# Setup stage reordering (position and small loads, angle tables, rope-table wait) and rotated PSUM bank assignment for the Strassen products in the trunk

A Trainium2 kernel in raw Bass, reviewed for correctness before it was run.

## The reference

~~~python
import jax, jax.numpy as jnp
from jax import lax
import numpy as np
D_MODEL = 1024
BATCH = 1
SEQ = 1024
DEPTH = 2
CHUNK = 64
Q_BLOCK = 128
HEAD_DIM = 64
ROT_DIM = HEAD_DIM // 4
ROPE_THETA = 500000.0
EPS = 1e-6
N_FOX_HEADS = 8
N_DSA_HEADS = 8
N_IDX_HEADS = 8
IDX_DIM = 64
TOPK_MAX = 256
FOX_W = N_FOX_HEADS * HEAD_DIM
DSA_W = N_DSA_HEADS * HEAD_DIM
EVEN_SIZES = (FOX_W, FOX_W, FOX_W, N_FOX_HEADS,
              DSA_W, HEAD_DIM, HEAD_DIM,
              N_IDX_HEADS * IDX_DIM, IDX_DIM, N_IDX_HEADS)
EVEN_IN = FOX_W * 3 + N_FOX_HEADS + DSA_W + 2 * HEAD_DIM + N_IDX_HEADS * IDX_DIM + IDX_DIM + N_IDX_HEADS
EVEN_MIX = FOX_W + DSA_W
N_SWA_HEADS = 16
N_SWA_KV = 2
WINDOW = 128
WINDOW_CHUNKS = WINDOW // CHUNK
ODD_SIZES = (N_SWA_HEADS * HEAD_DIM, N_SWA_KV * HEAD_DIM, N_SWA_KV * HEAD_DIM)
ODD_IN = N_SWA_HEADS * HEAD_DIM + 2 * N_SWA_KV * HEAD_DIM
ODD_MIX = N_SWA_HEADS * HEAD_DIM
D_FF = 2816
CONV_W = 3
N_EVEN = (DEPTH + 1) // 2
N_ODD = DEPTH // 2
kernel_name = 'hybrid_fox_dsa_swa_convffn'
F32 = jnp.float32
def rmsnorm(x, g):
    xf = x.astype(F32)
    y = xf * lax.rsqrt(jnp.mean(xf * xf, axis=-1, keepdims=True) + EPS)
    return (y * g.astype(F32)).astype(x.dtype)
def rope_tables(positions):
    inv_freq = ROPE_THETA ** (-jnp.arange(0, ROT_DIM, 2, dtype=F32) / ROT_DIM)
    ang = positions.astype(F32)[..., None] * inv_freq
    return jnp.cos(ang)[:, :, None, :], jnp.sin(ang)[:, :, None, :]
def partial_rope(x, cos, sin):
    half = ROT_DIM // 2
    xf = x.astype(F32)
    x1, x2, rest = xf[..., :half], xf[..., half:ROT_DIM], xf[..., ROT_DIM:]
    out = jnp.concatenate([x1 * cos - x2 * sin, x2 * cos + x1 * sin, rest], axis=-1)
    return out.astype(x.dtype)
def split_cols(t, sizes):
    return jnp.split(t, [int(o) for o in np.cumsum(sizes)[:-1]], axis=-1)
def forgetting_attention(q, k, v, log_f):
    B, S, H, D = q.shape
    nb = S // Q_BLOCK
    cum = jnp.cumsum(log_f.astype(F32), axis=1).transpose(0, 2, 1)
    kpos = jnp.arange(S)
    scale = D ** -0.5
    def block(i):
        start = i * Q_BLOCK
        qb = lax.dynamic_slice_in_dim(q, start, Q_BLOCK, axis=1)
        cq = lax.dynamic_slice_in_dim(cum, start, Q_BLOCK, axis=2)
        qpos = start + jnp.arange(Q_BLOCK)
        s = jnp.einsum('bqhd,bkhd->bhqk', qb, k, preferred_element_type=F32) * scale
        s = s + (cq[..., :, None] - cum[..., None, :])
        s = jnp.where(kpos[None, :] <= qpos[:, None], s, -jnp.inf)
        p = jax.nn.softmax(s, axis=-1)
        return jnp.einsum('bhqk,bkhd->bqhd', p.astype(v.dtype), v)
    out = lax.map(block, jnp.arange(nb))
    return out.transpose(1, 0, 2, 3, 4).reshape(B, S, H * D)
def dsa_attention(q, k, v, qi, ki, wi, topk):
    B, S, H, D = q.shape
    nb = S // Q_BLOCK
    kchunk = jnp.arange(S) // CHUNK
    scale = D ** -0.5
    gather = jax.vmap(lambda t, idx: t[idx])
    def block(i):
        start = i * Q_BLOCK
        qchunk = (start + jnp.arange(Q_BLOCK)) // CHUNK
        admissible = kchunk[None, :] <= qchunk[:, None]
        qb = lax.dynamic_slice_in_dim(q, start, Q_BLOCK, axis=1)
        qib = lax.dynamic_slice_in_dim(qi, start, Q_BLOCK, axis=1)
        wib = lax.dynamic_slice_in_dim(wi, start, Q_BLOCK, axis=1)
        dots = jnp.einsum('bqhd,bkd->bqhk', qib, ki, preferred_element_type=F32)
        iscore = jnp.einsum('bqhk,bqh->bqk', jax.nn.relu(dots), wib.astype(F32))
        iscore = jnp.where(admissible[None], iscore, -jnp.inf)
        _, sel = lax.top_k(iscore, topk)
        valid = (sel // CHUNK) <= qchunk[None, :, None]
        k_sel = gather(k, sel)
        v_sel = gather(v, sel)
        s = jnp.einsum('bqhd,bqkd->bhqk', qb, k_sel, preferred_element_type=F32) * scale
        s = jnp.where(valid[:, None], s, -jnp.inf)
        p = jax.nn.softmax(s, axis=-1)
        return jnp.einsum('bhqk,bqkd->bqhd', p.astype(v.dtype), v_sel)
    out = lax.map(block, jnp.arange(nb))
    return out.transpose(1, 0, 2, 3, 4).reshape(B, S, H * D)
def swa_sink_attention(q, k, v, sinks):
    B, S, Hq, D = q.shape
    Hkv = k.shape[2]
    G = Hq // Hkv
    nc = S // CHUNK
    pad = WINDOW_CHUNKS - 1
    qc = q.reshape(B, nc, CHUNK, Hkv, G, D)
    kpad = jnp.pad(k.reshape(B, nc, CHUNK, Hkv, D), ((0, 0), (pad, 0), (0, 0), (0, 0), (0, 0)))
    vpad = jnp.pad(v.reshape(B, nc, CHUNK, Hkv, D), ((0, 0), (pad, 0), (0, 0), (0, 0), (0, 0)))
    kb = jnp.concatenate([kpad[:, j:j + nc] for j in range(WINDOW_CHUNKS)], axis=2)
    vb = jnp.concatenate([vpad[:, j:j + nc] for j in range(WINDOW_CHUNKS)], axis=2)
    key_chunk = jnp.arange(nc)[:, None] - pad + jnp.arange(WINDOW_CHUNKS * CHUNK)[None, :] // CHUNK
    valid = key_chunk >= 0
    s = jnp.einsum('bcqhgd,bckhd->bchgqk', qc, kb, preferred_element_type=F32) * (D ** -0.5)
    s = jnp.where(valid[None, :, None, None, None, :], s, -jnp.inf)
    sink = sinks.astype(F32).reshape(1, 1, Hkv, G, 1, 1)
    m = jnp.maximum(jnp.max(s, axis=-1, keepdims=True), sink)
    e = jnp.exp(s - m)
    p = e / (jnp.sum(e, axis=-1, keepdims=True) + jnp.exp(sink - m))
    out = jnp.einsum('bchgqk,bckhd->bcqhgd', p.astype(v.dtype), vb)
    return out.reshape(B, S, Hq * D)
def even_mixer(h, w_in, b_forget, w_out, cos, sin, topk):
    B, S, _ = h.shape
    fq, fk, fv, flog, dq, dk, dv, iq, ik, iw = split_cols(h @ w_in, EVEN_SIZES)
    log_f = jax.nn.log_sigmoid((flog + b_forget).astype(F32))
    fox = forgetting_attention(fq.reshape(B, S, N_FOX_HEADS, HEAD_DIM),
                               fk.reshape(B, S, N_FOX_HEADS, HEAD_DIM),
                               fv.reshape(B, S, N_FOX_HEADS, HEAD_DIM), log_f)
    dq = partial_rope(dq.reshape(B, S, N_DSA_HEADS, HEAD_DIM), cos, sin)
    dk = partial_rope(dk[:, :, None, :], cos, sin)[:, :, 0]
    iq = partial_rope(iq.reshape(B, S, N_IDX_HEADS, IDX_DIM), cos, sin)
    ik = partial_rope(ik[:, :, None, :], cos, sin)[:, :, 0]
    iw = iw * (N_IDX_HEADS ** -0.5)
    dsa = dsa_attention(dq, dk, dv, iq, ik, iw, topk)
    return jnp.concatenate([fox, dsa], axis=-1) @ w_out
def odd_mixer(h, w_qkv, sinks, w_out, cos, sin):
    B, S, _ = h.shape
    q, k, v = split_cols(h @ w_qkv, ODD_SIZES)
    q = partial_rope(q.reshape(B, S, N_SWA_HEADS, HEAD_DIM), cos, sin)
    k = partial_rope(k.reshape(B, S, N_SWA_KV, HEAD_DIM), cos, sin)
    v = v.reshape(B, S, N_SWA_KV, HEAD_DIM)
    return swa_sink_attention(q, k, v, sinks) @ w_out
def conv_ffn(h, w_in, conv_w, conv_b, w_out):
    u = h @ w_in
    C = u.shape[-1]
    u = lax.conv_general_dilated(u, conv_w[:, None, :], window_strides=(1,),
                                 padding=[(CONV_W - 1, 0)],
                                 dimension_numbers=('NWC', 'WIO', 'NWC'),
                                 feature_group_count=C) + conv_b
    gate, val = jnp.split(u, 2, axis=-1)
    return (jax.nn.gelu(gate, approximate=True) * val) @ w_out
def setup_inputs(seed: int = 0) -> dict:
    key = jax.random.key(seed)
    ks = jax.random.split(key, 16)
    n = jax.random.normal
    x = n(ks[0], (BATCH, SEQ, D_MODEL), F32)
    positions = (jax.random.randint(ks[1], (BATCH, 1), 0, 4096)
                 + jnp.arange(SEQ)[None, :]).astype(jnp.int32)
    norm_gains = 1.0 + 0.05 * n(ks[2], (DEPTH, 4, D_MODEL), F32)
    even_w_in = n(ks[3], (N_EVEN, D_MODEL, EVEN_IN), F32) * D_MODEL ** -0.5
    even_b_forget = 3.0 + 0.5 * n(ks[4], (N_EVEN, N_FOX_HEADS), F32)
    even_w_out = n(ks[5], (N_EVEN, EVEN_MIX, D_MODEL), F32) * EVEN_MIX ** -0.5
    odd_w_qkv = n(ks[6], (N_ODD, D_MODEL, ODD_IN), F32) * D_MODEL ** -0.5
    odd_sinks = 0.5 * n(ks[7], (N_ODD, N_SWA_HEADS), F32)
    odd_w_out = n(ks[8], (N_ODD, ODD_MIX, D_MODEL), F32) * ODD_MIX ** -0.5
    ffn_w_in = n(ks[9], (DEPTH, D_MODEL, 2 * D_FF), F32) * D_MODEL ** -0.5
    ffn_conv_w = n(ks[10], (DEPTH, CONV_W, 2 * D_FF), F32) * CONV_W ** -0.5
    ffn_conv_b = 0.01 * n(ks[11], (DEPTH, 2 * D_FF), F32)
    ffn_w_out = n(ks[12], (DEPTH, D_FF, D_MODEL), F32) * D_FF ** -0.5
    return {'x': x, 'positions': positions, 'norm_gains': norm_gains,
            'even_w_in': even_w_in, 'even_b_forget': even_b_forget, 'even_w_out': even_w_out,
            'odd_w_qkv': odd_w_qkv, 'odd_sinks': odd_sinks, 'odd_w_out': odd_w_out,
            'ffn_w_in': ffn_w_in, 'ffn_conv_w': ffn_conv_w, 'ffn_conv_b': ffn_conv_b,
            'ffn_w_out': ffn_w_out}
def reference(x, positions, norm_gains, even_w_in, even_b_forget, even_w_out,
              odd_w_qkv, odd_sinks, odd_w_out, ffn_w_in, ffn_conv_w, ffn_conv_b, ffn_w_out):
    S = x.shape[1]
    topk = min(TOPK_MAX, S // 4)
    cos, sin = rope_tables(positions)
    for layer in range(DEPTH):
        g = norm_gains[layer]
        h = rmsnorm(x, g[0])
        if layer % 2 == 0:
            j = layer // 2
            mix = even_mixer(h, even_w_in[j], even_b_forget[j], even_w_out[j], cos, sin, topk)
        else:
            j = layer // 2
            mix = odd_mixer(h, odd_w_qkv[j], odd_sinks[j], odd_w_out[j], cos, sin)
        x = x + rmsnorm(mix, g[1])
        h = rmsnorm(x, g[2])
        x = x + rmsnorm(conv_ffn(h, ffn_w_in[layer], ffn_conv_w[layer], ffn_conv_b[layer],
                                 ffn_w_out[layer]), g[3])
    return x
_drawn_inputs = setup_inputs
def setup_inputs(seed=0):
    import zlib
    import numpy as np
    out = dict(_drawn_inputs(seed))
    spreads = {}
    factors = {'odd_sinks': 8.0, 'ffn_conv_b': 4.343}
    for name, (base, spread) in spreads.items():
        noise = np.random.default_rng([zlib.crc32(name.encode()), seed]).standard_normal(out[name].shape)
        drawn = base * np.exp(spread * noise) if base else spread * noise
        out[name] = __import__('jax').numpy.asarray(drawn.astype(out[name].dtype))
    for name, factor in factors.items():
        out[name] = (out[name] * factor).astype(out[name].dtype)
    return out
~~~

## The kernel before

This version passed the check below.

Parts that the change does not touch are left out, as marked.

~~~python
from contextlib import ExitStack
import numpy as np
import concourse.bass as bass
from concourse import mybir
F32 = mybir.dt.float32
F32R = mybir.dt.float32r
BF16 = mybir.dt.bfloat16
I32 = mybir.dt.int32
U32 = mybir.dt.uint32
ALU = mybir.AluOpType
ACT = mybir.ActivationFunctionType
AX = mybir.AxisListType
P = 128
T = 1024
D = 1024
KT = D // P
TB = T // P
HALF = 512
HD = 64
CHUNK = 64
ROT = HD // 4
ROPE_THETA = 500000.0
EPS = 1e-6
TOPK = 256
NH = 8
DFF = 2816
FT = DFF // P
NGROUP = FT // 2
BIG = 1e30
VW = HD + 1
C_FQ, C_FV, C_FLOG, C_DQ, C_DK, C_DV, C_IQ, C_IK, C_IW = 0, 1024, 1536, 1544, 2056, 2120, 2184, 2696, 2760
C_OQ, C_OK, C_OV = 0, 1024, 1152
K_ID, K_ROT, K_TRI, K_SWA, K_DSA1, K_CHUNK = 0, 128, 256, 384, 640, 768
K_FREQ, K_EPS, K_ONE, K_NROW, K_BIT, K_END = 896, 897, 898, 899, 908, 940
def constants():
# ... lines 36 to 39 left out
    for base in (0, HD):
        for j in range(ROT // 2):
            c[base + j + ROT // 2, K_ROT + base + j] = -1.0
            c[base + j, K_ROT + base + j + ROT // 2] = 1.0
    c[:, K_TRI:K_TRI + P] = np.where(k <= q, 0.0, -BIG)
    c[:, K_CHUNK:K_CHUNK + P] = np.where(k // CHUNK <= q // CHUNK, 0.0, -BIG)
    kk = np.arange(2 * P)[None, :] // CHUNK - 2
    c[:, K_SWA:K_SWA + 2 * P] = np.where((kk <= q // CHUNK) & (kk >= q // CHUNK - 1), 0.0, -BIG)
    inv = np.float32(ROPE_THETA) ** (-np.arange(0, ROT, 2, dtype=np.float32) / np.float32(ROT))
    c[:, K_FREQ] = np.repeat(inv, P // len(inv))
    c[:, K_EPS] = EPS
    bits = np.array([1 << (30 - i) for i in range(31)] + [0], np.uint32)
# ... lines 52 to 56 left out
WIDTH = [(b + 1) * P for b in range(TB)]
PACK = [sum(WIDTH[2:b]) for b in range(TB)]
packed = lambda b: slice(PACK[b], PACK[b] + WIDTH[b])
class Stage:
# ... lines 61 to 67 left out
    def sb(self, name, shape, dt=F32, side="left"):
        return self.ctx.enter_context(self.nc.sbuf_tensor(f"{self.name}_{name}", shape, dt, side=side))
    def ps(self, name, shape):
        return self.ctx.enter_context(self.nc.psum_tensor(f"{self.name}_{name}", shape, F32))
    def sem(self, name):
        Stage.used.append(self.nc.alloc_semaphore(f"{self.name}_{name}"))
# ... lines 74 to 104 left out
LAST_STEPS = in_order(
# ... lines 106 to 111 left out
class FrontWeights:
    N_KEY, N_MISC, N_IQ, N_FQK, N_DQ, N_FV = 0, 1, 2, 6, 14, 18
    N_ALL = N_FV + 4
    FV_AT = (2, 3, 0, 1)
    EARLY = 2
    def __init__(self, st, w):
        self.raw = [st.sb(f"raw{s}", [P, KT, P], side="right") for s in range(2)]
        self.w_hi, self.w_lo = st.sb("w_hi", [P, 4, KT, P], F32R, side="right"), st.sb("w_lo", [P, 4, KT, P], F32R, side="right")
        self.prod = [st.ps(f"prod{s}", [P, T]) for s in range(2)]
        self.w_in = [st.sem(f"w_in{s}") for s in range(2)]
        self.hi_done, self.lo_done, self.prod_done = st.sem("hi_done"), st.sem("lo_done"), st.sem("prod_done")
        self.w = w.rearrange("(k p) c -> p k c", p=P)
    def pieces(self, n):
        if n == self.N_KEY:
            return [(C_IK, HD, 0), (C_DK, HD, HD)]
        if n == self.N_MISC:
            return [(C_FLOG, 32, 0), (C_IW - 24, 32, 32), (C_DV, HD, HD)]
        if n >= self.N_FV:
            return [(C_FV + P * self.FV_AT[n - self.N_FV], P, 0)]
        if n >= self.N_DQ:
            return [(C_DQ + P * (n - self.N_DQ), P, 0)]
        return [(C_FQ + P * (n - self.N_FQK), P, 0)] if n >= self.N_FQK else [(C_IQ + P * (n - self.N_IQ), P, 0)]
    def load(self, sp, n):
        if n >= 2:
            sp.wait_ge(self.lo_done, n - 1)
# ... lines 137 to 151 left out
def setup_stage(nc, g, x, positions, norm_gains, conv_w, conv_b, b_forget, consts, gain, act, fw):
    with Stage(nc, "setup") as st:
# ... lines 154 to 156 left out
        grow = st.sb("grow", [P, D])
        rows = st.sb("rows", [88, 4, P])
        ss, std, inv = (st.sb(n, [P, TB]) for n in ("ss", "std", "inv"))
        pos_i = st.sb("pos_i", [P, P // 2], I32)
        freq = st.sb("freq", [P, 2])
        ang, kturn, red, turn_sin, turn_cos = (st.sb(x, [P, P // 2]) for x in ("ang", "kturn", "red", "turn_sin", "turn_cos"))
        ps = [st.ps(f"ps{i}", [P, KT, P]) for i in range(2)]
        pt = fw.prod[1][:, HALF:T]
        const_in, x_in, small_in, pos_in = st.sem("const_in"), [st.sem(f"x_in{b}") for b in range(TB)], st.sem("small_in"), st.sem("pos_in")
        gain_in = st.sem("gain_in")
        sq_done, std_done, inv_done, h_ready = st.sem("sq_done"), st.sem("std_done"), st.sem("inv_done"), st.sem("h_ready")
        turned, hi_done, lo_done = st.sem("turned"), st.sem("hi_done"), st.sem("lo_done")
        small_t, small_c = st.sem("small_t"), st.sem("small_c")
        ang_step, red_ready, sin_done = st.sem("ang_step"), st.sem("red_ready"), st.sem("sin_done")
        plain, turns_out, turns_in = st.sem("plain"), st.sem("turns_out"), st.sem("turns_in")
        with nc.Block() as block:
            @block.sync
            def _(sp):
                xv = x[0].rearrange("(b p) d -> p b d", p=P)
                for b in range(TB):
                    sp.dma_start(xin[:, b, :], xv[:, b, :]).then_inc(x_in[b], 16)
                    if b == 0:
                        sp.dma_start(g.const[:], consts).then_inc(const_in, 16)
                    if b == 3:
                        fw.load(sp, 0)
                        fw.load(sp, 1)
                sp.wait_ge(sin_done, 2)
                sp.dma_start(g.turn_dram[0].rearrange("f (c q) -> (f c) q", q=P // 2), turn_sin[:]).then_inc(turns_out, 16)
                sp.dma_start(g.turn_dram[1].rearrange("f (c q) -> (f c) q", q=P // 2), turn_cos[:]).then_inc(turns_out, 16)
                sp.wait_ge(turns_out, 32)
                sp.wait_ge(plain, 2)
                for i, table in enumerate((g.sin, g.cos)):
                    for r in (0, ROT // 2, HD, HD + ROT // 2):
                        sp.dma_start(table[r:r + ROT // 2, :], g.turn_dram[i]).then_inc(turns_in, 16)
                fw.load(sp, 2)
                fw.load(sp, 3)
                sp.wait_ge(turns_in, 128)
            @block.scalar
            def _(sc):
                chunks = positions.rearrange("a (c q) -> (a c) q", q=P // 2)
                for f in range(ROT // 2):
                    sc.dma_start(pos_i[ROT * f:ROT * f + ROT, :], chunks).then_inc(pos_in, 16)
                sc.dma_start(freq[:], consts[:, K_FREQ:K_FREQ + 2]).then_inc(pos_in, 16)
                sc.dma_start(grow[:], gain.partition_broadcast(P)).then_inc(gain_in, 16)
                cw = conv_w.rearrange("l t (f p) -> (l t f) p", p=P)
                for i in range(3):
                    sc.dma_start(rows[:, i, :], cw[88 * i:88 * i + 88, :]).then_inc(small_in, 16)
                sc.dma_start(rows[:, 3, :], conv_b.rearrange("l (f p) -> (l f) p", p=P)).then_inc(small_in, 16)
                sc.dma_start(g.bf[:, 0:1], b_forget.rearrange("a h -> h a")).then_inc(small_in, 16)
                def hi(b):
                    sc.wait_ge(turned, b + 1)
                    sc.activation(act.block(act.hi, b), ps[b % 2][:], ACT.Copy).then_inc(hi_done, 1)
                sc.wait_ge(red_ready, 1)
                sc.activation(turn_sin[:], red[:], ACT.Sin).then_inc(sin_done, 1)
                sc.wait_ge(red_ready, 2)
                sc.activation(turn_cos[:], kturn[:], ACT.Sin).then_inc(sin_done, 1)
                sc.wait_ge(const_in, 16)
                for b in range(TB):
                    sc.wait_ge(x_in[b], 16)
                    if b:
                        sc.wait_ge(sq_done, b)
                    sc.activation(junk[:], xin[:, b, :], ACT.Square, accum_out=ss[:, b:b + 1]).then_inc(sq_done, 1)
                    sc.wait_ge(sq_done, b + 1)
                    sc.activation(std[:, b:b + 1], ss[:, b:b + 1], ACT.Sqrt, bias=g.const[:, K_EPS:K_EPS + 1],
                                  scale=1.0 / D).then_inc(std_done, 1)
                    if b:
                        hi(b - 1)
                    if b in (3, 5):
                        fw.hi(sc, b // 2 - 1)
                hi(TB - 1)
            @block.tensor
            def _(pe):
                pe.wait_ge(const_in, 16)
                ident = g.const[:, K_ID:K_ID + P]
                for b in range(TB):
                    pe.wait_ge(h_ready, b + 1)
                    if b >= 2:
                        pe.wait_ge(lo_done, b - 1)
# ... lines 235 to 237 left out
                    if b >= 4:
                        if b == 4:
                            pe.wait_ge(lo_done, 4)
                        n, half = divmod(b - 4, 2)
                        pe.wait_ge(fw.lo_done, n + 1)
                        for k in range(4 * half, 4 * half + 4):
                            fw.first_half(pe, n, k, act)
                pe.wait_ge(small_in, 80)
                for i in range(4):
                    mm = pe.transpose(pt[:, 88 * i:88 * i + 88], rows[:, i, :], ident[0:88, 0:88])
                mm.then_inc(small_t, 1)
            @block.vector
            def _(dve):
                steps = [0]
                def link(ins):
                    steps[0] += 1
                    ins.then_inc(ang_step, 1)
                    dve.wait_ge(ang_step, steps[0])
                def angles():
                    dve.wait_ge(pos_in, 16 * (ROT // 2 + 1))
                    link(dve.tensor_copy(ang[:], pos_i[:]))
                    link(dve.tensor_scalar(ang[:], ang[:], freq[:, 0:1], None, ALU.mult))
                    magic = float(1.5 * 2 ** 23)
                    link(dve.tensor_scalar(kturn[:], ang[:], float(1 / (2 * np.pi)), magic, ALU.mult, ALU.add))
                    link(dve.tensor_scalar(kturn[:], kturn[:], -magic, None, ALU.add))
                    two_pi = 2 * np.pi
                    c1 = 6.28125
# ... lines 265 to 267 left out
                    for c in (c1, c2, c3):
                        link(dve.scalar_tensor_tensor(out=red[:], in0=kturn[:], scalar=float(-c), in1=src[:],
                                                      op0=ALU.mult, op1=ALU.add))
                        src = red
                    link(dve.tensor_scalar(red[:], red[:], 3.14159, -3.14159, ALU.min, ALU.max))
                    dve.tensor_scalar(ang[:], red[:], -1.0, None, ALU.mult).then_inc(red_ready, 1)
                    dve.wait_ge(red_ready, 1)
                    link(dve.tensor_tensor(ang[:], ang[:], red[:], ALU.max))
                    dve.tensor_scalar(kturn[:], ang[:], -1.0, float(np.pi / 2), ALU.mult, ALU.add).then_inc(red_ready, 1)
                def lo(b):
                    dve.wait_ge(hi_done, b + 1)
                    dve.tensor_tensor(act.block(act.lo, b), ps[b % 2][:], act.block(act.hi, b).bitcast(F32),
                                      ALU.subtract).then_inc(lo_done, 1)
                angles()
                dve.wait_ge(gain_in, 16)
                for b in range(TB):
                    dve.wait_ge(std_done, b + 1)
                    dve.reciprocal(inv[:, b:b + 1], std[:, b:b + 1]).then_inc(inv_done, 1)
                    dve.wait_ge(inv_done, b + 1)
                    if b >= 2:
                        dve.wait_ge(turned, b - 1)
                    dve.scalar_tensor_tensor(out=h[:, b % 2, :], in0=xin[:, b, :], scalar=inv[:, b:b + 1], in1=grow[:],
                                             op0=ALU.mult, op1=ALU.mult).then_inc(h_ready, 1)
                    if b:
                        lo(b - 1)
                lo(TB - 1)
                dve.wait_ge(small_t, 1)
                dve.tensor_copy(g.conv[:], pt[:, 0:352]).then_inc(small_c, 1)
                dve.wait_ge(small_c, 1)
            @block.gpsimd
            def _(pool):
                pool.memset(g.sin[:], 0.0).then_inc(plain, 1)
                pool.memset(g.cos[:], 1.0).then_inc(plain, 1)
                for n in range(2):
                    fw.lo(pool, n)
def hi_weight_passes(pe, outs, w_hi, x_hi, x_lo, first):
    for x, a in ((x_hi, first), (x_lo, False)):
# ... lines 305 to 311 left out
def even_front_stage(nc, g, fw, act, fqk, dq, fv, kk, dv, iw, isc, packs, select, rounds):
    N_KEY, N_MISC, N_IQ, N_FQK, N_DQ, N_FV = fw.N_KEY, fw.N_MISC, fw.N_IQ, fw.N_FQK, fw.N_DQ, fw.N_FV
    ROPED = [N_KEY] + [N_IQ + i for i in range(4)] + [N_DQ + i for i in range(4)]
    BLOCKS = range(2, TB)
    NB = len(BLOCKS)
    steps = [(h, b) for h in range(NH) for b in BLOCKS]
    PER = 2 * NB
    FIRST_DOTS = 4
# ... lines 320 to 322 left out
    RELS = len(rel)
# ... lines 324 to 336 left out
    with Stage(nc, "front") as st:
        w_hi, w_lo, prod = fw.w_hi, fw.w_lo, fw.prod
        aux = [st.ps(f"aux{s}", [P, T]) for s in range(2)]
        hi_done, lo_done, prod_done, taken = fw.hi_done, fw.lo_done, fw.prod_done, st.sem("taken")
        rot_done, cos_done, sin_done, rope_done = (st.sem(x) for x in ("rot_done", "cos_done", "sin_done", "rope_done"))
        misc_turned, misc_taken = st.sem("misc_turned"), st.sem("misc_taken")
        key_hi, key_lo, q_hi, q_lo = st.sem("key_hi"), st.sem("key_lo"), st.sem("q_hi"), st.sem("q_lo")
# ... lines 344 to 346 left out
        H = [slice(h * HALF, (h + 1) * HALF) for h in range(2)]
# ... lines 348 to 351 left out
        def wait_bank(pe, kind, i):
# ... lines 353 to 356 left out
            if was == "rot" and N_IQ <= j < N_FQK:
                pe.wait_ge(sin_done, ROPED.index(j) + 1)
            elif was == "rot":
                pe.wait_ge(rope_done, ROPED.index(j) + 1)
# ... lines 361 to 364 left out
        with nc.Block() as block:
            @block.sync
            def _(sp):
                for n in range(4, fw.N_ALL):
                    fw.load(sp, n)
                    if n == N_FQK:
                        sp.wait_ge(forget_step, 8)
# ... lines 372 to 374 left out
            def _(sc):
                def hi(n):
                    fw.hi(sc, n)
                def take(n):
                    sc.wait_ge(prod_done, n + 1)
# ... lines 380 to 447 left out
            def _(pool):
                pool.memset(dv[:, :, HD:VW], 1.0).then_inc(ones_set, 1)
                for n in range(2, fw.N_ALL):
                    fw.lo(pool, n)
                    if n == N_DQ:
                        pool.wait_ge(dots_done, len(steps))
                        pool.memset(fv[:, :, :, HD:VW], 1.0).then_inc(ones_set, 1)
            @block.tensor
            def _(pe):
# ... lines 457 to 468 left out
                def dots(n):
                    h, b = steps[n]
                    if n % NB == 0:
                        pe.wait_ge(q_lo, h + 1)
                    wait_bank(pe, "dots", n)
# ... lines 474 to 477 left out
                def project(n, scores=None, before=None):
                    pe.wait_ge(hi_done, n + 1)
                    if n >= 2:
                        pe.wait_ge(taken, n - 1)
                    left = slice(1 if n < fw.EARLY else 0, 2)
                    outs, x_hi, x_lo = [prod[n % 2][:, h] for h in H][left], act.hi[left], act.lo[left]
                    for k in range(KT):
# ... lines 485 to 523 left out
            def _(dve):
                def rope(n):
                    r, dst, turned = ROPED.index(n) + 1, dest(n), bank("rot", n)
                    if N_IQ <= n < N_FQK:
                        dve.wait_ge(rope_done, r - 1)
                        dve.wait_ge(rot_done, r)
                        dve.tensor_tensor(misc, turned[:], g.sin[:], ALU.mult).then_inc(sin_done, 1)
                        dve.tensor_tensor(dst, dst, g.cos[:], ALU.mult).then_inc(cos_done, 1)
                        dve.wait_ge(sin_done, r)
                        dve.wait_ge(cos_done, r)
                        dve.tensor_tensor(dst, dst, misc, ALU.add).then_inc(rope_done, 1)
# ... lines 535 to 537 left out
                def rope_part(n, part):
# ... lines 539 to 542 left out
                    elif part == 1:
                        dve.wait_ge(rot_done, r)
                        dve.tensor_tensor(turned[:], turned[:], g.sin[:], ALU.mult).then_inc(sin_done, 1)
                    else:
                        dve.wait_ge(cos_done, r)
                        dve.wait_ge(sin_done, r)
                        dve.tensor_tensor(dst, dst, turned[:], ALU.add).then_inc(rope_done, 1)
                def pack_heads(i):
# ... lines 551 to 558 left out
                def forget_cumulation():
# ... lines 560 to 565 left out
                    link(dve.memset(ones, 1.0))
                    link(dve.tensor_scalar(z, z, g.bf[:, 0:1], None, ALU.add))
                    link(dve.tensor_scalar(a, z, -1.0, None, ALU.mult))
                    link(dve.tensor_tensor(a, a, z, ALU.min))
# ... lines 570 to 574 left out
                def add_score(n):
                    h, b = steps[n]
                    o, s, weight = isc[:, packed(b)], rel[n % RELS][:, 0:WIDTH[b]], iw[:, b, h:h + 1]
                    dve.wait_ge(rel_done, n + 1)
                    if h == 0:
                        dve.tensor_scalar(o, s, weight, None, ALU.mult).then_inc(summed, 1)
                    else:
                        dve.wait_ge(summed, n - NB + 1)
                        dve.scalar_tensor_tensor(out=o, in0=s, scalar=weight, in1=o, op0=ALU.mult, op1=ALU.add).then_inc(summed, 1)
                rope(N_KEY)
                for r in range(2):
                    dve.wait_ge(key_hi, r + 1)
                    dve.tensor_tensor(k_lo[HD * r:HD * r + HD, :], kk[0:HD, :], k_hi[0:HD, :].bitcast(F32), ALU.subtract).then_inc(key_lo, 1)
                take_misc()
                dve.wait_ge(misc_taken, 2)
                forget_cumulation()
                rope(N_IQ)
                pack_heads(0)
                for i in range(4):
# ... lines 594 to 611 left out
FIRST_ROPED = 13
SIGNS_BY_TILE = (0, 2, 4, 6, 8, 10, 12, 14, 16, 18, 20)
EARLY_ROUNDS = 29
KB = 1024
class OddFront:
    N_KEY, N_V, N_Q, N_ALL = 0, 1, 2, 10
    ROPED = [0] + [2 + i for i in range(8)]
    COLUMN = [C_OK, C_OV] + [C_OQ + P * i for i in range(8)]
    PAIRS, ROWS = 4, 8
    NG = 4 * TB
    LAST_SLOT = 4 * TB + 4
    EARLY = 2
    def __init__(self, nc, g, st, base, act, new_act, w, sinks, early, w_mix, mix_rows, x_src, x_mid, gains, ps, stats, x_in, x_out, gain_in,
# ... lines 625 to 633 left out
        K = base
# ... lines 635 to 637 left out
        W = K + 64 * KB
# ... lines 639 to 660 left out
        self.sink, self.nsink = at("sink", [P, 8, 2], F32, small), at("nsink", [P, 8], F32, small + 64)
        rows = [self.ROWS, self.PAIRS]
        self.mx, self.nbias, self.arg, self.es, self.den, self.inv = (
            at(x, [P] + rows, F32, small + 96 + 128 * i) for i, x in enumerate(("mx", "nbias", "arg", "es", "den", "inv")))
        self.ss, self.var, self.rstd = stats
        self.tmp, self.half = ([at(f"{x}{i}", [P, TB], F32, K + 90 * KB + 384 + 64 * j + 32 * i) for i in range(2)] for j, x in enumerate(("tmp", "half")))
# ... lines 667 to 673 left out
        self.hi_done, self.lo_done, self.prod_done, self.taken = st.sem("whi"), st.sem("wlo"), st.sem("prod_done"), st.sem("taken")
        self.rot_done, self.cos_done, self.sin_done, self.rope_done = (st.sem(x) for x in ("rot_done", "cos_done", "sin_done", "rope_done"))
        self.v_turned, self.v_taken, self.ones_set, self.sink_ready = (st.sem(x) for x in ("v_turned", "v_taken", "ones_set", "sink_ready"))
        self.key_hi, self.key_lo, self.q_hi, self.q_lo = (st.sem(x) for x in ("key_hi", "key_lo", "q_hi", "q_lo"))
# ... lines 678 to 724 left out
    def sync(self, sp, load_up):
# ... lines 726 to 738 left out
        sp.dma_start(self.g2[:], self.gains[1].partition_broadcast(P)).then_inc(self.gain_in, 16)
        rows = self.x_src.rearrange("(b p) d -> b p d", p=P)
        for b in range(TB):
            if b == 0:
                sp.wait_ge(self.rope_done, len(self.ROPED))
            else:
                sp.wait_ge(self.x_out[(b - 1) % 2], 16 * ((b - 1) // 2 + 1))
                sp.wait_ge(self.h_ready, b)
            sp.dma_start(self.x[:], rows[b]).then_inc(self.x_in[b % 2], 16)
            if b == TB - 2:
                load_up(0)
                load_up(1)
    def scalar(self, sc, split_w):
        N_KEY, N_V, N_Q, N_ALL, NG = self.N_KEY, self.N_V, self.N_Q, self.N_ALL, self.NG
# ... lines 753 to 886 left out
    def tensor(self, pe):
        N_KEY, N_V, N_Q, N_ALL, NG = self.N_KEY, self.N_V, self.N_Q, self.N_ALL, self.NG
        act, ident = self.act, self.g.const[:, K_ID:K_ID + P]
        H = [slice(h * HALF, (h + 1) * HALF) for h in range(2)]
# ... lines 891 to 1017 left out
    def vector(self, dve):
        N_KEY, N_V, N_Q, N_ALL, NG, g = self.N_KEY, self.N_V, self.N_Q, self.N_ALL, self.NG, self.g
        def rope(n):
            r, dst, bank = self.ROPED.index(n) + 1, self.dest(n)[:], self.rot_bank(n)[:]
            dve.wait_ge(self.rot_done, r)
            dve.tensor_tensor(dst, dst, g.cos[:], ALU.mult).then_inc(self.cos_done, 1)
            dve.tensor_tensor(bank, bank, g.sin[:], ALU.mult).then_inc(self.sin_done, 1)
            dve.wait_ge(self.cos_done, r)
            dve.wait_ge(self.sin_done, r)
            dve.tensor_tensor(dst, dst, bank, ALU.add).then_inc(self.rope_done, 1)
        def pack_keys():
# ... lines 1029 to 1040 left out
        def greatest(n):
            kv, c = self.where(n)
            dve.wait_ge(self.S_ready, n + 1)
            dve.tensor_reduce(self.mx[:, n % self.ROWS, :], self.S[n % 2].rearrange("p (u k) -> p u k", u=self.PAIRS)[:, :, 0:self.keys_of(c)],
                              AX.X, ALU.max).then_inc(self.mx_ready, 1)
            dve.wait_ge(self.mx_ready, n + 1)
            dve.scalar_tensor_tensor(out=self.nbias[:, n % self.ROWS, :], in0=self.mx[:, n % self.ROWS, :], scalar=-0.125,
# ... lines 1048 to 1122 left out
class Selection:
    ROUNDS = 31
    ORDER = (7, 2, 6, 3, 5, 4)
    BLOCKS = range(2, TB)
    BY_SIGN = (7, 6, 5)
    BY_COUNT = (4, 2, 3)
# ... lines 1129 to 1275 left out
def causal_stage(nc, g, name, heads, keys, key_rows, steps, o_tm, forget=False, select=None, rounds=0):
    parts = [(n, c, min(x["nk"], c + HALF)) for n, x in enumerate(steps) for c in range(0, x["nk"], HALF)]
    N, NPARTS = len(steps), len(parts)
    first = [next(j for j, p in enumerate(parts) if p[0] == n) for n in range(N)]
    last = [j - 1 for j in first[1:]] + [NPARTS - 1]
    RING, AHEAD, EXP_AHEAD, NP, ROWS, GRP = 3, 5, 3, 6, 8, 4
    BEHIND, PT = 2, 4
    HEADS = len(heads)
    by_dve = [not forget and c > 0 for n, c, e in parts]
    dve_upto = [sum(by_dve[:j + 1]) for j in range(NPARTS)]
    with Stage(nc, name) as st:
        S = [st.ps(f"S{s}", [P, HALF]) for s in range(RING)]
        TR = [st.ps(f"TR{s}", [P, HALF]) for s in range(RING)]
        O = [st.ps(f"O{s}", [P, 512]) for s in range(2)]
# ... lines 1290 to 1338 left out
        with nc.Block() as block:
# ... lines 1340 to 1396 left out
            def _(act):
                def exp(n):
                    nk = steps[n]["nk"]
                    act.wait_ge(S_taken, last[n] + 1)
                    act.activation(prob[:, n % NP, 0:nk], prob[:, n % NP, 0:nk], ACT.Exp,
                                   bias=low[:, n % ROWS, last[n] - first[n]:last[n] - first[n] + 1], scale=-1.0).then_inc(exp_done, 1)
                def copy(j):
# ... lines 1404 to 1426 left out
            def _(dve):
                def bias_max(j):
                    n, c, e = parts[j]
                    i = j - first[n]
                    dve.wait_ge(S_ready, j + 1)
                    if n >= NP and i == 0:
                        dve.wait_ge(T_ready, last[n - NP] + 1)
                    if forget and n % TB == 0:
                        dve.wait_ge(negc_in[steps[n]["h"] % 2], 16 * (steps[n]["h"] // 2 + 1))
                    if i:
                        dve.wait_ge(S_taken, j)
                    dve.tensor_tensor_reduce(prob[:, n % NP, c:e], S[j % RING][:, 0:e - c], bias(n, c, e), -0.125,
                                             low[:, n % ROWS, i - 1:i] if i else BIG, ALU.add, ALU.min,
                                             low[:, n % ROWS, i:i + 1]).then_inc(S_taken, 1)
# ... lines 1441 to 1506 left out
def trunk_stage(nc, g, name, layer, act, w_mix, mix_rows, w_in, w_out, gains, x_src, x_mid, x_dst, onward, ps, odd_mixer=None, ahead=None):
    PLAIN = 3
    NT_UP = 2 * PLAIN
    NS = FT - PLAIN
    NP = 7 * NS
    A11, S2, S1, S3, A12, S4, A22 = range(7)
    DT = FT // 2
    NQ = 7 * DT
    P1, P7, P6, P4, P5, P2, P3 = range(7)
    WHOLE = 5
    MIX_PIECES = len(mix_rows(0))
    MIX_ROWS = P // MIX_PIECES
    MIX_LOADS = 0 if odd_mixer else 2 * MIX_PIECES
    base = -(-nc.sbuf_base // 32) * 32
    ends = [base]
    def at(nm, shape, dt, offset):
        t = nc.alloc_sbuf_tensor_at(f"{name}_{nm}", shape, dt, offset=offset)
        size = int(np.prod(shape[1:])) * (2 if dt == BF16 else 4)
        ends[0] = max(ends[0], offset + size)
        return t
    if odd_mixer:
        G, SMALL, RING, Y, RAW = base, base + 90 * KB, base + 90 * KB + 512, base + 114 * KB + 512, base + 122 * KB + 512
        odd_input, act = act, act_halves(nc, "odd_act", base + 130 * KB + 512)
    else:
        RING, RAW, Y, G = base, base + 24 * KB, base + 32 * KB, base + 40 * KB
        SMALL = base + 128 * KB
    HALF_OF = act.offset
# ... lines 1534 to 1537 left out
    QUARTER = KT // 2
# ... lines 1539 to 1545 left out
    raw_pair = [{x: at(f"raw_{x}", [P, KT, P], F32, G + 48 * KB + 4 * KB * i) for i, x in enumerate("gv")}, None]
    w_slots = [G + 56 * KB, G + 60 * KB] + [RING + 8 * KB * (c % 3) + 4 * KB * i for c in range(NT_UP - 3, NT_UP) for i in range(2)]
    NW, NB = len(w_slots), 8
    s_hi = [at(f"s_hi{i}", [P, QUARTER, P], F32R, a) for i, a in enumerate(w_slots)]
# ... lines 1550 to 1558 left out
    class Norm:
        def __init__(self, nm, rows, ring, th):
            self.g1, self.g2 = at(f"g1{nm}", [P, D], F32, rows), at(f"g2{nm}", [P, D], F32, rows + 4 * KB)
            self.x = [at(f"x{i}{nm}", [P, D], F32, ring + 4 * KB * i) for i in range(2)]
            self.junk = at(f"junk{nm}", [P, D], BF16, ring + 8 * KB)
            self.h = [at(f"h{i}{nm}", [P, D], F32, th + 4 * KB * i) for i in range(2)]
    R = HALF_OF
# ... lines 1566 to 1568 left out
    A_AT, B_AT = (3, 5, 1), (4, 0, 2)
# ... lines 1570 to 1574 left out
    NR = 4
# ... lines 1576 to 1588 left out
    H = [slice(h * HALF, (h + 1) * HALF) for h in range(2)]
# ... lines 1590 to 1596 left out
    with Stage(nc, name) as st:
# ... lines 1598 to 1628 left out
        odd = odd_mixer and OddFront(nc, g, st, base, odd_input, act, *odd_mixer, w_mix, mix_rows, x_src, x_mid, gains, ps,
                                     ([ss1, ss2], [std1, std2], [inv1, inv2]), x_in, x_out, gain_in[0],
                                     sq1, iv1, sq2, iv2, mixed, summed, h_ready)
        last_in = lambda n, ring: n + (NP - 1 - n) // ring * ring
        slot_free = lambda u: last_in(2 + u, NW) + 1
        MIXES = 0 if odd else TB
        if ahead:
# ... lines 1636 to 1638 left out
        Y_AT, X_AT = (5, 6, 7, 0), (2, 1, 3, 4)
        TURN_AT = [5, 6, 7, 0] + [5, 6, 7] * 4
        def ps_bank(i):
            return ps[i // 2][:, H[i % 2]]
        def out_bank(p, b):
            return ps_bank(out_bank_index(p, b))
        def turn_bank(i):
            return ps_bank(TURN_AT[i])
        def wait_turn_bank(eng, i):
            before = [u for u in range(i) if TURN_AT[u] == TURN_AT[i]]
# ... lines 1649 to 1666 left out
        NEAR = [0, 1, 2, 3, DT, DT + 1, 4, DT + 2, 5, DT + 3] + [i for q in range(NR, DT) for i in ((q + 2, DT + q) if q + 2 < DT else (DT + q,))]
# ... lines 1668 to 1678 left out
        for q in range(-1, steps_of(P3)):
            early = {P7: "t3", P6: "t2", P4: "t4", P5: "t1"}.get((q + 1) // DT)
            late = {P1: "s3", P7: "s2", P6: "s1", P4: "s4"}.get(q // DT)
            for kind, j in ((early, (q + 1) % DT), (late, q % DT)):
                if kind:
                    sum_at[kind, j] = len(sum_at) + 1
        def out_bank_index(p, b):
            return (X_AT if p in (P1, P6, P5, P3) else Y_AT)[b]
        def out_h_of(b):
            return c2[:, b, :] if b < TB // 2 else n_out.h[b % 2][:]
        def all_products(eng):
            eng.wait_ge(product_done, NP)
        def wait_act(eng):
            eng.wait_ge(odd.h_lo_done, 2 * TB) if odd else eng.wait_ge(lo_done, TB)
        def bank(m):
            return ps[m % NB // 2][:, H[m % 2]]
        def wait_taken(eng, m):
            r, q = divmod(m, 7)
            eng.wait_ge({A11: first_done, S2: merge_done, S1: part_done, S3: third_done, A12: c11_done, S4: c12_done, A22: c21_done}[q], r + 1)
        def weight_of(r, q):
            raw = raw_pair[raw_set(r)]
            return {A11: raw["g"][:, 0:QUARTER, :], A12: raw["g"][:, QUARTER:KT, :], S4: raw["g"][:, QUARTER:KT, :],
                    S3: raw["v"][:, 0:QUARTER, :], A22: raw["v"][:, QUARTER:KT, :], S1: w_sum[0][:], S2: w_sum[1][:]}[q]
        with nc.Block() as block:
            @block.sync
            def _(sp):
# ... lines 1705 to 1726 left out
                def load_pair(r):
# ... lines 1728 to 1731 left out
                    for j, x in enumerate("gv"):
                        if r < 2 and raw_set(r) == 1:
                            sp.wait_ge(up_lo, NT_UP - 1 + j)
                        c = (off[x] + PLAIN + r) * P
                        sp.dma_start(raw_pair[raw_set(r)][x][:], wi[:, :, c:c + P]).then_inc(pair_in[raw_set(r)], 16)
# ... lines 1737 to 1748 left out
                def load_wt(j):
                    if j == 0:
                        sp.wait_ge(product_done, NP - 2)
                    if j >= 4:
                        sp.wait_ge(wt_in[j % 4], 16 * (j // 4))
                    sp.dma_start(wt[:, j, :], wo[(DT + j) * P:(DT + j + 1) * P, H[1]]).then_inc(wt_in[j % 4], 16)
                def load_quarter(i):
                    x, j = divmod(i, DT)
                    f, h = ((j, 1), (j, 0), (DT + j, 0), (DT + j, 1))[x]
                    if i == 0:
                        sp.wait_ge(product_done, NP - 4)
                    if i == DT:
                        sp.wait_ge(product_done, NP - 3)
                    if i == 2 * DT:
                        sp.wait_ge(gate_done, FT)
# ... lines 1764 to 1792 left out
                if raw_set(0) == 0:
                    load_pair(0)
                for u in range(4, NT_UP):
                    load_up(u)
                for r in range(1 - raw_set(0), 2):
# ... lines 1798 to 1841 left out
            def _(sc):
# ... lines 1843 to 1977 left out
                def hi(m):
# ... lines 1979 to 1984 left out
                    if m in (2, 4, 6):
                        sc.wait_ge(tile_done, NT_UP - 3 + m // 2)
                    if m >= NW:
                        sc.wait_ge(product_done, m - NW + 1)
# ... lines 1989 to 2062 left out
            def _(pool):
# ... lines 2064 to 2083 left out
                for k in range(QUARTER):
                    x_sums(k)
                    if k + 3 < NT_UP:
                        lo(k + 3)
                for r in range(NS):
# ... lines 2089 to 2102 left out
            def _(pe):
# ... lines 2104 to 2127 left out
                                          [x[:, k, :] for x in act.hi], [x[:, k, :] for x in act.lo], k == 0, k == KT - 1)
                    mm.then_inc(tile_done, 1)
                def product(m):
                    r, q = divmod(m, 7)
                    x_hi, x_lo = {A11: (act.hi[0][:, 0:QUARTER], act.lo[0][:, 0:QUARTER]), A12: (act.hi[0][:, QUARTER:KT], act.lo[0][:, QUARTER:KT]),
                                  S4: (act.hi[1][:, QUARTER:KT], act.lo[1][:, QUARTER:KT]), S2: (t_hi[2], t_lo[2]), S1: (t_hi[1], t_lo[1]),
                                  S3: (t_hi[3], t_lo[3]), A22: (t_hi[4], t_lo[4])}[q]
                    pe.wait_ge(s_lo_done, m + 1)
                    if m < NB:
                        u = max(u for u in range(NT_UP) if u % 4 == m // 2)
                        pe.wait_ge(conv["gv"[u % 2]], u // 2 + 1)
                    else:
                        wait_taken(pe, m - NB)
                    if r == 0 and q == S2:
                        pe.wait_ge(t_lo_done, 3 * QUARTER)
                    if r == 0 and q == A22:
                        pe.wait_ge(t4_lo_done, 1)
                    for k in range(QUARTER):
                        mm = three_passes(pe, [bank(m)], s_hi[m % NW][:, k, :], s_lo[m % NW][:, k, :], [x_hi[:, k, :]], [x_lo[:, k, :]],
                                          k == 0, k == QUARTER - 1)
                    mm.then_inc(product_done, 1)
                def wait_out_bank(p, b):
                    if p == P1 or p == P7:
                        wait_taken(pe, last_in(out_bank_index(p, b), NB))
                    elif p == P6:
                        pe.wait_ge(p1_kept, b + 1)
                    elif p == P4:
                        pe.wait_ge(p7_kept, b + 1)
                    elif p == P5:
                        pe.wait_ge(u2_kept, b + 1)
                    elif p == P2:
                        pe.wait_ge(o21_done, b + 1)
                    else:
# ... lines 2161 to 2223 left out
                for u in range(2):
                    up_half(u, 1).then_inc(tile_done, 1)
                for u in range(2, NT_UP):
                    up_tile(u)
                for m in range(NP):
                    product(m)
                for q in range(steps_of(P3) + WHOLE):
# ... lines 2231 to 2525 left out
def build(nc, x, positions, norm_gains, even_w_in, even_b_forget, even_w_out, odd_w_qkv, odd_sinks, odd_w_out,
# ... lines 2527 to 2531 left out
    with Stage(nc, "main") as st:
# ... lines 2533 to 2537 left out
        g.negc_dram = nc.dram_tensor("negc_dram", [NH, T], F32).ap()
        g.gated_dram = nc.dram_tensor("gated_dram", [FT, P, T], F32).ap()
        g.turn_dram = nc.dram_tensor("turn_dram", [2, ROT // 2, T], F32).ap()
        x_mid = nc.dram_tensor("x_mid", [T, D], F32).ap()
        x_odd = nc.dram_tensor("x_odd", [T, D], F32).ap()
# ... lines 2543 to 2599 left out
_INS = ['x', 'positions', 'norm_gains', 'even_w_in', 'even_b_forget', 'even_w_out', 'odd_w_qkv', 'odd_sinks',
        'odd_w_out', 'ffn_w_in', 'ffn_conv_w', 'ffn_conv_b', 'ffn_w_out']
def kernel(**inputs):
# ... lines 2603 to 2607 left out
    args = [nc.dram_tensor(n, a.shape, mybir.dt.from_np(a.dtype), kind="ExternalInput").ap() for n, a in arrays.items()]
    out = nc.dram_tensor("out_x", (1, T, D), F32, kind="ExternalOutput").ap()
# ... lines 2610 to 2612 left out
~~~

## The change

The setup stage should start normalising x sooner. The position, frequency, convolution and bias loads move from the ScalarE queue to the SP queue, the angle work on VectorE moves after block 5, and ScalarE does its sines just before its last `hi`. The wait for the rope tables moves out of setup to the first VectorE use in the front stage, through a semaphore owned by `FrontWeights`. In the trunk, product `m` takes bank `(m + 4) % 8`, so the first products use banks whose plain up-projection tiles were consumed earliest, and P1 uses banks that are released first at the end.

~~~diff
--- before.py
+++ after.py
@@ -119,8 +119,9 @@
         self.w_hi, self.w_lo = st.sb("w_hi", [P, 4, KT, P], F32R, side="right"), st.sb("w_lo", [P, 4, KT, P], F32R, side="right")
         self.prod = [st.ps(f"prod{s}", [P, T]) for s in range(2)]
         self.w_in = [st.sem(f"w_in{s}") for s in range(2)]
         self.hi_done, self.lo_done, self.prod_done = st.sem("hi_done"), st.sem("lo_done"), st.sem("prod_done")
+        self.turns_in = st.sem("turns_in")
         self.w = w.rearrange("(k p) c -> p k c", p=P)
     def pieces(self, n):
         if n == self.N_KEY:
             return [(C_IK, HD, 0), (C_DK, HD, HD)]
@@ -167,63 +168,65 @@
         sq_done, std_done, inv_done, h_ready = st.sem("sq_done"), st.sem("std_done"), st.sem("inv_done"), st.sem("h_ready")
         turned, hi_done, lo_done = st.sem("turned"), st.sem("hi_done"), st.sem("lo_done")
         small_t, small_c = st.sem("small_t"), st.sem("small_c")
         ang_step, red_ready, sin_done = st.sem("ang_step"), st.sem("red_ready"), st.sem("sin_done")
-        plain, turns_out, turns_in = st.sem("plain"), st.sem("turns_out"), st.sem("turns_in")
+        plain, turns_out = st.sem("plain"), st.sem("turns_out")
         with nc.Block() as block:
             @block.sync
             def _(sp):
                 xv = x[0].rearrange("(b p) d -> p b d", p=P)
                 for b in range(TB):
                     sp.dma_start(xin[:, b, :], xv[:, b, :]).then_inc(x_in[b], 16)
                     if b == 0:
                         sp.dma_start(g.const[:], consts).then_inc(const_in, 16)
-                    if b == 3:
+                    if b == 5:
                         fw.load(sp, 0)
-                        fw.load(sp, 1)
+                fw.load(sp, 1)
+                chunks = positions.rearrange("a (c q) -> (a c) q", q=P // 2)
+                for f in range(ROT // 2):
+                    sp.dma_start(pos_i[ROT * f:ROT * f + ROT, :], chunks).then_inc(pos_in, 16)
+                sp.dma_start(freq[:], consts[:, K_FREQ:K_FREQ + 2]).then_inc(pos_in, 16)
+                cw = conv_w.rearrange("l t (f p) -> (l t f) p", p=P)
+                for i in range(3):
+                    sp.dma_start(rows[:, i, :], cw[88 * i:88 * i + 88, :]).then_inc(small_in, 16)
+                sp.dma_start(rows[:, 3, :], conv_b.rearrange("l (f p) -> (l f) p", p=P)).then_inc(small_in, 16)
+                sp.dma_start(g.bf[:, 0:1], b_forget.rearrange("a h -> h a")).then_inc(small_in, 16)
                 sp.wait_ge(sin_done, 2)
                 sp.dma_start(g.turn_dram[0].rearrange("f (c q) -> (f c) q", q=P // 2), turn_sin[:]).then_inc(turns_out, 16)
                 sp.dma_start(g.turn_dram[1].rearrange("f (c q) -> (f c) q", q=P // 2), turn_cos[:]).then_inc(turns_out, 16)
                 sp.wait_ge(turns_out, 32)
                 sp.wait_ge(plain, 2)
                 for i, table in enumerate((g.sin, g.cos)):
                     for r in (0, ROT // 2, HD, HD + ROT // 2):
-                        sp.dma_start(table[r:r + ROT // 2, :], g.turn_dram[i]).then_inc(turns_in, 16)
+                        sp.dma_start(table[r:r + ROT // 2, :], g.turn_dram[i]).then_inc(fw.turns_in, 16)
                 fw.load(sp, 2)
                 fw.load(sp, 3)
-                sp.wait_ge(turns_in, 128)
             @block.scalar
             def _(sc):
-                chunks = positions.rearrange("a (c q) -> (a c) q", q=P // 2)
-                for f in range(ROT // 2):
-                    sc.dma_start(pos_i[ROT * f:ROT * f + ROT, :], chunks).then_inc(pos_in, 16)
-                sc.dma_start(freq[:], consts[:, K_FREQ:K_FREQ + 2]).then_inc(pos_in, 16)
                 sc.dma_start(grow[:], gain.partition_broadcast(P)).then_inc(gain_in, 16)
-                cw = conv_w.rearrange("l t (f p) -> (l t f) p", p=P)
-                for i in range(3):
-                    sc.dma_start(rows[:, i, :], cw[88 * i:88 * i + 88, :]).then_inc(small_in, 16)
-                sc.dma_start(rows[:, 3, :], conv_b.rearrange("l (f p) -> (l f) p", p=P)).then_inc(small_in, 16)
-                sc.dma_start(g.bf[:, 0:1], b_forget.rearrange("a h -> h a")).then_inc(small_in, 16)
                 def hi(b):
                     sc.wait_ge(turned, b + 1)
                     sc.activation(act.block(act.hi, b), ps[b % 2][:], ACT.Copy).then_inc(hi_done, 1)
-                sc.wait_ge(red_ready, 1)
-                sc.activation(turn_sin[:], red[:], ACT.Sin).then_inc(sin_done, 1)
-                sc.wait_ge(red_ready, 2)
-                sc.activation(turn_cos[:], kturn[:], ACT.Sin).then_inc(sin_done, 1)
-                sc.wait_ge(const_in, 16)
-                for b in range(TB):
+                def root(b):
                     sc.wait_ge(x_in[b], 16)
                     if b:
                         sc.wait_ge(sq_done, b)
                     sc.activation(junk[:], xin[:, b, :], ACT.Square, accum_out=ss[:, b:b + 1]).then_inc(sq_done, 1)
                     sc.wait_ge(sq_done, b + 1)
                     sc.activation(std[:, b:b + 1], ss[:, b:b + 1], ACT.Sqrt, bias=g.const[:, K_EPS:K_EPS + 1],
                                   scale=1.0 / D).then_inc(std_done, 1)
-                    if b:
-                        hi(b - 1)
-                    if b in (3, 5):
-                        fw.hi(sc, b // 2 - 1)
+                sc.wait_ge(const_in, 16)
+                for b in range(TB):
+                    root(b)
+                    if b >= 2:
+                        hi(b - 2)
+                    if b in (4, 6):
+                        fw.hi(sc, b // 2 - 2)
+                hi(TB - 2)
+                sc.wait_ge(red_ready, 1)
+                sc.activation(turn_sin[:], red[:], ACT.Sin).then_inc(sin_done, 1)
+                sc.wait_ge(red_ready, 2)
+                sc.activation(turn_cos[:], kturn[:], ACT.Sin).then_inc(sin_done, 1)
                 hi(TB - 1)
             @block.tensor
             def _(pe):
                 pe.wait_ge(const_in, 16)
@@ -277,9 +280,8 @@
                 def lo(b):
                     dve.wait_ge(hi_done, b + 1)
                     dve.tensor_tensor(act.block(act.lo, b), ps[b % 2][:], act.block(act.hi, b).bitcast(F32),
                                       ALU.subtract).then_inc(lo_done, 1)
-                angles()
                 dve.wait_ge(gain_in, 16)
                 for b in range(TB):
                     dve.wait_ge(std_done, b + 1)
                     dve.reciprocal(inv[:, b:b + 1], std[:, b:b + 1]).then_inc(inv_done, 1)
@@ -289,8 +291,10 @@
                     dve.scalar_tensor_tensor(out=h[:, b % 2, :], in0=xin[:, b, :], scalar=inv[:, b:b + 1], in1=grow[:],
                                              op0=ALU.mult, op1=ALU.mult).then_inc(h_ready, 1)
                     if b:
                         lo(b - 1)
+                    if b == 5:
+                        angles()
                 lo(TB - 1)
                 dve.wait_ge(small_t, 1)
                 dve.tensor_copy(g.conv[:], pt[:, 0:352]).then_inc(small_c, 1)
                 dve.wait_ge(small_c, 1)
@@ -580,8 +584,9 @@
                         dve.tensor_scalar(o, s, weight, None, ALU.mult).then_inc(summed, 1)
                     else:
                         dve.wait_ge(summed, n - NB + 1)
                         dve.scalar_tensor_tensor(out=o, in0=s, scalar=weight, in1=o, op0=ALU.mult, op1=ALU.add).then_inc(summed, 1)
+                dve.wait_ge(fw.turns_in, 128)
                 rope(N_KEY)
                 for r in range(2):
                     dve.wait_ge(key_hi, r + 1)
                     dve.tensor_tensor(k_lo[HD * r:HD * r + HD, :], kk[0:HD, :], k_hi[0:HD, :].bitcast(F32), ALU.subtract).then_inc(key_lo, 1)
@@ -1689,10 +1694,12 @@
         def all_products(eng):
             eng.wait_ge(product_done, NP)
         def wait_act(eng):
             eng.wait_ge(odd.h_lo_done, 2 * TB) if odd else eng.wait_ge(lo_done, TB)
+        def bank_index(m):
+            return (m + NB // 2) % NB
         def bank(m):
-            return ps[m % NB // 2][:, H[m % 2]]
+            return ps_bank(bank_index(m))
         def wait_taken(eng, m):
             r, q = divmod(m, 7)
             eng.wait_ge({A11: first_done, S2: merge_done, S1: part_done, S3: third_done, A12: c11_done, S4: c12_done, A22: c21_done}[q], r + 1)
         def weight_of(r, q):
@@ -2133,9 +2140,9 @@
                                   S4: (act.hi[1][:, QUARTER:KT], act.lo[1][:, QUARTER:KT]), S2: (t_hi[2], t_lo[2]), S1: (t_hi[1], t_lo[1]),
                                   S3: (t_hi[3], t_lo[3]), A22: (t_hi[4], t_lo[4])}[q]
                     pe.wait_ge(s_lo_done, m + 1)
                     if m < NB:
-                        u = max(u for u in range(NT_UP) if u % 4 == m // 2)
+                        u = max(u for u in range(NT_UP) if u % 4 == bank_index(m) // 2)
                         pe.wait_ge(conv["gv"[u % 2]], u // 2 + 1)
                     else:
                         wait_taken(pe, m - NB)
                     if r == 0 and q == S2:
@@ -2147,9 +2154,9 @@
                                           k == 0, k == QUARTER - 1)
                     mm.then_inc(product_done, 1)
                 def wait_out_bank(p, b):
                     if p == P1 or p == P7:
-                        wait_taken(pe, last_in(out_bank_index(p, b), NB))
+                        wait_taken(pe, max(m for m in range(NP) if bank_index(m) == out_bank_index(p, b)))
                     elif p == P6:
                         pe.wait_ge(p1_kept, b + 1)
                     elif p == P4:
                         pe.wait_ge(p7_kept, b + 1)
~~~

## The check

The check is the build for the chip, then a run in the instruction-level simulator with its race detector on. The run must end, and the outputs must be finite and agree with the reference within bounds. The ways it can end:

A. it passes
B. a data race: two accesses to the same memory (SBUF, PSUM or DRAM) that nothing orders, a PSUM bank conflict among them
C. a semaphore race: a wait that different increments can meet, or an increment or clear that is not ordered with a wait and can change what the wait sees
D. deadlock or hang: instructions wait on each other for ever, whether the build finds the cycle, the simulator stops, or the run times out
E. NaN or inf turns up in an output or on the way
F. wrong values: finite, but they differ from the reference by more than the check allows
G. a read of memory that was never written or still holds another tile's data, or an access out of bounds
H. the build refuses the kernel: no space, an operand or instruction that the hardware rules do not allow, or a check of the builder such as low-precision accumulation
I. the chip stops the program with an error

## The review, before the run

**Setup, deadlock.** ScalarE now runs root 0, 1, 2, hi 0, root 3, hi 1, root 4, hi 2, fw.hi 0, root 5, hi 3, root 6, hi 4, fw.hi 1, root 7, hi 5, hi 6, both sines, hi 7.
- VectorE `lo(b-1)` at trip b needs `hi_done >= b`. `hi(b-1)` follows `root(b+1)`, which needs only x and `sq_done`.
- `hi(b-1)` needs `turned >= b`, which needs `h_ready >= b` and `lo_done >= b-2`, both from earlier VectorE trips.
- PE at b = 4 waits for `lo_done` 4 and `fw.lo_done` 1. `lo(3)` needs `hi(3)`, behind `fw.hi(0)`, which needs only its load. At b = 6, `fw.lo_done` 2 needs `fw.hi(1)`, behind `hi(4)`.
- `angles()` runs after `lo(4)` and needs `pos_in` 144. SP issues those loads with no wait before them; its first wait, `sin_done`, follows them.
- ScalarE waits for `red_ready` after `hi(6)`. `lo(6)` is therefore satisfied first, and `hi(7)` follows the sines. No cycle.

**Setup, counts.**
- `pos_in` is 8 + 1 DMAs, 144.
- `small_in` is 3 + 1 + 1 DMAs, 80.
- `turns_in` is 8 DMAs, 128.
- Each wait asks for the full total, so no partial completion can satisfy it.

**Buffers in setup.**
- `junk` is protected by `sq_done`, `h[b % 2]` by `turned`, and `ps[b % 2]` by `lo_done >= b-1`. These guards are unchanged.
- `pt` is the right half of `prod[1]`, outside the half named by `first_half`.
- ScalarE reads `red` and `kturn` only after their `red_ready` increments.

**Rope tables across the stage end.** The table DMAs still in flight read `turn_dram` and write `g.sin` and `g.cos`, none of it setup's own SBUF. `turn_sin` and `turn_cos` are finished with, by `turns_out` 32. The memsets precede the DMAs through `plain` 2. In the front stage `dve.wait_ge(fw.turns_in, 128)` precedes `rope(N_KEY)`. The visible table reads are on VectorE, and the front Pool block, shown whole, has none. The semaphore lives as long as `fw.hi_done`, which already spans both stages.

**Trunk, first eight products.** Up tiles 0..5 use `ps[0,1,2,3,0,1]`. Products 0–3 now use `ps[2]` and `ps[3]`, so the last tiles are u = 2 and 3, and the waits are `conv` g ≥ 2 and v ≥ 2. Products 4–7 use `ps[0]` and `ps[1]`, with u = 4 and 5 and waits of 3. The expression uses `bank_index(m) // 2`, so wait and bank agree. From m = 8 on, `wait_taken(pe, m - NB)` still names the previous user, because the rotation keeps period 8.

**Trunk, output phase.** NP = 133. The last users of banks 1..7, 0 become m = 125..131, 132. P1 on (2, 1, 3, 4) waits for 126, 125, 127, 128. P7 on (5, 6, 7, 0) waits for 129..132. The `max(...)` expression gives these values. The old `last_in` would have been wrong, and it was replaced.

**Least trust: ordering that used to be implied.**
- `product_done >= 1` formerly implied `conv` g ≥ 3; now it implies only g ≥ 2.
- P1 formerly implied `third_done`, `c11_done`, `c12_done` and `c21_done` at 19. Now only P7 does.
- If a destination of `first` shares bytes with a temporary of conv tile 4, or the destination of `p1_kept` shares bytes with an operand of the last c11 or c21, and nothing else orders the two accesses, a race appears.
- That consumer code is not shown. Buffer reuse across r must already have its own guards, since a product waits only for its operands and its bank, so explicit waits are likely.
- A consumer that bypassed `bank(m)` would also break, but `bank` is the evident single accessor.

**Numerics, shapes, build.** The arithmetic is the same. The moved loads are plain HWDGE copies without casts, legal from SP. The total number of semaphores is unchanged, and `ps_bank` is defined before `bank` is called.

Chances: A 75%, B 12%, C 2%, D 3%, E 1%, F 3%, G 2%, H 1%, I 1%.

Forecast: A.

## The result

The version passed the check. It also gave the right result on a Trainium2 chip.

## Which parts matter

Each of these was run through the same check:

- the change without its part at lines 209 to 225 (from `sc.wait_ge(red_ready, 1)`) of the kernel before: deadlocked ("DeadlockException: Deadlock detected! / simulate(): machine quiescent with 47 timeline(s) still parked — deadlock: /   core 0 I-101: parked on SemWait { wait: SyncWait { sync_type: semaphore, id: 131, ant_name: Some("setup_red_ready"), wait_mode: sem_ge_imm, wait_value: Some(1), wait_reg: None }, receive_overhead_ns: 8 }")

## Why

**ScalarE order against VectorE order.** This is the part the evidence decides.

After the change, `angles()` stands on VectorE behind `if b == 5:`, after `lo(4)`. The sines stand on ScalarE after `hi(TB - 2)`. `lo(4)` needs `hi_done` 5, which comes from `hi(4)`, and `hi(4)` is earlier on ScalarE than `sc.wait_ge(red_ready, 1)`. Trip 5 on VectorE needs `std_done` 6, from `root(5)`, which is earlier still. So nothing that VectorE needs from ScalarE before `angles()` stands behind that wait.

The run that left ScalarE's old lines 209 to 225 in place deadlocked. There, `sc.wait_ge(red_ready, 1)` stands before the loop that produces every `std_done`. On VectorE, `dve.wait_ge(std_done, b + 1)` of trip 0 stands before `angles()`, the only producer of `red_ready`. ScalarE waits for VectorE's `red_ready`, and VectorE waits for ScalarE's `std_done`. The message names the first half: a wait for `setup_red_ready` to reach 1.

By the same order, sines placed anywhere before `hi(4)` would also close a cycle. That placement was not run.

**Small loads on SP.** `angles()` needs `pos_in` 144, from nine DMAs. The transposes of `rows` need `small_in` 80, from five. SP issues all fourteen before `sp.wait_ge(sin_done, 2)`. Had they been put after that wait, SP would wait for the sines, the sines for `angles()`, and `angles()` for SP's loads. That order was not run.

**Rope tables over the stage boundary.** Setup no longer waits for the eight table DMAs. They write `g.sin` and `g.cos` and read `g.turn_dram`. `sp.wait_ge(turns_out, 32)` already covers the reads of `turn_sin` and `turn_cos`. VectorE meets `dve.wait_ge(fw.turns_in, 128)` before `rope(N_KEY)`. Eight times 16 is 128, so the wait needs every DMA complete. Whether something in the lines left out would also order rope's table reads after the DMA writes is not shown; a version without the wait was not run.

**Trunk banks at the start.** `bank_index(m)` is `(m + 4) % 8`.

| Products | PSUM | Last plain tiles | Waits |
|---|---|---|---|
| 0–3 | `ps[2]`, `ps[3]` | u = 2, 3 | `conv` 2 |
| 4–7 | `ps[0]`, `ps[1]` | u = 4, 5 | `conv` 3 |

From product 8 on, `wait_taken(pe, m - NB)` still names the previous user, because the period stays eight.

**Trunk banks at the end.** NP is 133. The last users of banks 1 to 7 and 0 are products 125 to 132. P1 uses banks 2, 1, 3, 4 and waits for 126, 125, 127, 128. P7 uses 5, 6, 7, 0 and waits for 129 to 132. `max(m for m in range(NP) if bank_index(m) == out_bank_index(p, b))` gives exactly these.

A stale wait expression here need not have failed. With the old start expression, product 0 would wait for `conv` g 3 and product 2 for v 3. Both precede products 4 and 6 on the in-order PE, so those banks would be covered. With the old `last_in`, P7 would name 125 to 128, but P1 would name 129 to 132. If P1's waits come first on PE, P7's banks are covered. P1's own banks, last used by 125 to 128, would rest on whether the semaphores that stand for 129 to 132 imply those for 125 to 128, and the lines that would show this are left out. Neither version was run.

**What is not settled.** Several consumers in the trunk are left out. That weaker waits at product 0 and at P1 expose no other buffer rests on the passing race detector, not on lines that can be read. No run isolates the trunk change or the `turns_in` move.

## On a chip

The right result on a Trainium2 chip is given, so correctness there is not open for that run. Nothing shown says whether the new order is faster, or how the moved DMAs and sines fall in time. The page "DMA: Bandwidth & Descriptors" of the Trainium skill supports the `turns_in` wait: only the full count says that all the data has landed, and 128 is the full count of eight DMAs.

## The review in hindsight

The forecast was right. The deciding steps were "`angles()` runs after `lo(4)`" and "ScalarE waits for `red_ready` after `hi(6)`", together with the listing of ScalarE's order. The run without the ScalarE part shows that ScalarE's old order makes the two engines wait on each other.

The review did not work out how far up the sines could move. The bound is `hi(4)`, because `angles()` follows `lo(4)`.

One sentence, if read as a forecast of failure, says more than was traced: "The old `last_in` would have been wrong, and it was replaced." The old expression names the wrong products for the new banks. However, its waits for P1 would fall on products 129 to 132, the last users of P7's banks, and PE executes in order. Whether that version fails or only waits longer was not traced, and no run shows it.

The concern over orderings formerly implied by stronger waits was fair. The printed lines cannot close it; the pass closed it for this run.

## What to carry to other kernels

When work that passes between two engines is moved on one of them, list both engines' programs in order and find the last item each needs from the other before the move and after it. Here VectorE's `angles()` moved behind waits on ScalarE's results, and leaving ScalarE's sines at the head of its program deadlocked. The producer's move and the consumer's move are one change, and neither can be taken alone without repeating that check.
